# A change to a kernel

A Trainium2 kernel in raw Bass. Each change is traced through the code before it is run; then its result is given, and at the end why.

## The inputs

From the reference program:

~~~python
D_MODEL = 1024
BATCH = 1
SEQ = 1024
DEPTH = 1
CHUNK = 64
N_META = 16
EPS = 1e-6
POOL_GROUPS = 4
POOL_WINDOWS = (2, 4, 8, 16)
POOL_WIDTH = D_MODEL // 4
POOL_GDIM = POOL_WIDTH // POOL_GROUPS
CONV_WIDTH = D_MODEL // 4
CONV_KSIZE = 31
FOX_HEADS = 8
FOX_HEAD_DIM = 64
FOX_WIDTH = FOX_HEADS * FOX_HEAD_DIM
Q_BLOCK = 128
N_BRANCH = 3
IN_SPLITS = (POOL_WIDTH, CONV_WIDTH, CONV_WIDTH, FOX_WIDTH, FOX_WIDTH, FOX_WIDTH, FOX_HEADS, N_BRANCH * D_MODEL)
N_IN = sum(IN_SPLITS)
N_GROUPS = 4
EXPERTS_PER_GROUP = 4
N_EXPERTS = N_GROUPS * EXPERTS_PER_GROUP
TOP_K = 2
EXPERT_HIDDEN = D_MODEL // 4
MAX_STREAM_OFFSET = 4096
D_RNN = D_MODEL
LRU_BLOCK_W = 256
LRU_BLOCKS = D_RNN // LRU_BLOCK_W
CONV_W = 4
LRU_C = 8.0
MLA_HEADS = 16
V_HEAD = D_MODEL // MLA_HEADS
QK_NOPE = 64
QK_ROPE = 32
QK_HEAD = QK_NOPE + QK_ROPE
Q_LORA = 768
KV_LORA = 256
ROPE_THETA = 10000.0
N_BRANCH_2 = 2
IN_SPLITS_2 = (D_RNN, D_RNN, Q_LORA, KV_LORA, QK_ROPE, N_BRANCH_2 * D_MODEL)
def setup_inputs(seed=0):
    out = dict(first_inputs(seed))
    for name, value in second_inputs(seed + 1).items():
        if name != "x":
            out[name + "_2"] = value
    return out
def setup_inputs(seed=0):
    import zlib
    import numpy as np
    out = dict(_drawn_inputs(seed))
    spreads = {}
    factors = {'router_g_b': 3.791,
     'router_e_b': 6.258,
     'lru_ba_2': 54.642,
     'lru_bx_2': 33.655,
     'q_a_g_2': 4.033,
     'kv_a_g_2': 3.708,
     'q_norm_g_2': 4.871,
     'k_norm_g_2': 4.809,
     'router_group_b_2': 17.303,
     'router_expert_b_2': 13.926}
    for name, (base, spread) in spreads.items():
        noise = np.random.default_rng([zlib.crc32(name.encode()), seed]).standard_normal(out[name].shape)
        drawn = base * np.exp(spread * noise) if base else spread * noise
        out[name] = __import__('jax').numpy.asarray(drawn.astype(out[name].dtype))
    for name, factor in factors.items():
        out[name] = (out[name] * factor).astype(out[name].dtype)
    return out
~~~

## The kernel

This version passes the check below. Parts that the changes do not touch are left out, as marked.

~~~python
from contextlib import ExitStack, contextmanager
import concourse.bass as bass
from concourse import mybir
F32 = mybir.dt.float32
F32R = mybir.dt.float32r
BF16 = mybir.dt.bfloat16
I32 = mybir.dt.int32
U32 = mybir.dt.uint32
ALU = mybir.AluOpType
ACT = mybir.ActivationFunctionType
AX = mybir.AxisListType
P = 128
D = 1024
KD = D // P
S = 1024
NT = S // P
META = 16
BANK = 512
HALVES = [(0, BANK), (BANK, S)]
# ... lines 20 to 24 left out
H1, DH = 8, 64
T1 = S + META
AT_A, AT_BV, AT_Q, AT_K, AT_BG = 0, 2, 4, 8, 12
# ... lines 28 to 38 left out
ONE_ROW = 96
class Steps:
    def __init__(self, eng, sem):
        self.eng, self.sem, self.total, self.base, self.n = eng, sem, 0, 0, 0
# ... lines 43 to 46 left out
    def enter(self, i, per):
        self.base, self.n = i * per + self.total, 0
    def leave(self, passes, per):
        assert self.n == per, (self.n, per)
        self.total += passes * per
        self.base, self.n = self.total, 0
class Stage:
    def __init__(self, nc, name, ctx):
        self.nc, self.name, self.ctx, self.sems = nc, name, ctx, []
    def sb(self, name, shape, dt=F32):
        return self.ctx.enter_context(self.nc.sbuf_tensor(f"{self.name}_{name}", shape, dt))
    def ps(self, name, shape=(P, BANK), dt=F32):
        return self.ctx.enter_context(self.nc.psum_tensor(f"{self.name}_{name}", list(shape), dt))
    def banks(self, name, n):
        return [self.ps(f"{name}{i}") for i in range(n)]
    def sem(self, name):
        s = self.nc.alloc_semaphore(f"{self.name}_{name}")
        self.sems.append(s)
        return s
    def sem_n(self, name, n=2):
        return [self.sem(f"{name}{i}") for i in range(n)]
# ... lines 68 to 70 left out
        st = Stage(nc, name, ctx)
# ... lines 72 to 77 left out
        last = pe.matmul(out, lhsT, rhs, start=(n == 0), stop=(n == len(pairs) - 1))
# ... lines 79 to 87 left out
def split(eng, own, raw, high, low, step=False):
# ... lines 89 to 97 left out
def constants(nc, st0, rows):
    ident = st0.sb("ident", [P, P])
# ... lines 100 to 116 left out
    with stage(nc, "const") as st:
# ... lines 118 to 120 left out
        s_rows = st.sem("rows_loaded")
# ... lines 122 to 124 left out
        with nc.Block() as block:
            @block.vector
            def _(dve):
# ... lines 128 to 140 left out
                g, at, _ = where["qk_g"]
# ... lines 142 to 172 left out
    for name, (g, at, n) in where.items():
        out[name] = cols[g][:, at:at + n]
    g, at, _ = where["qk_g"]
    out["qk_g"] = cols[g][:, at:at + 2]
    g, at, n = where["latent_g"]
    assert where["kv_a_g"][:2] == (g, at + n) and where["k_g"][:2] == (where["qk_g"][0], where["qk_g"][1] + 1)
    out["latent_g"] = cols[g][:, at:at + (QL + KVL) // P]
    return dict(ident=ident, identb=identb, ones=ones, zeros=zeros,
                causal=(causal_qk, causal_kq), chunk=(chunk_qk, chunk_kq)), out
def norm_to_features(nc, cst, name, load, g_row, uT, first, prefetch):
    n = len(load)
    R = 4
    with stage(nc, name) as st:
# ... lines 186 to 188 left out
        ss = st.sb("sums", [P, n])
        ms = st.sb("mean", [P, n])
        root = st.sb("root", [P, n])
        inv = st.sb("inverse", [P, n])
        turn = [st.banks(f"turn{q}_", 2) for q in range(2)]
        s_g = st.sem("gain_loaded")
        s_pre = st.sem("prefetched")
        s_x = st.sem_n("x_loaded", R)
        s_sum = st.sem("sums_ready")
        s_mean = st.sem("mean_ready")
        s_root = st.sem("root_ready")
        s_inv = st.sem("inverse_ready")
# ... lines 201 to 204 left out
        with nc.Block() as block:
# ... lines 206 to 218 left out
            def halves(t):
                rows = load[t][1]
                at = first + sum(r for _, r in load[:t])
                for h in range(2):
                    src = turn[t % 2][h][:].rearrange("p (c t) -> p c t", c=4)[:, :, 0:rows]
# ... lines 224 to 246 left out
            def _(dve):
# ... lines 248 to 253 left out
                for t in range(n + 1):
                    if t < n:
                        rows = load[t][1]
                        at = slice(t, t + 1)
# ... lines 258 to 284 left out
def project_features(nc, name, w, c0, runs, uT, pieces, out, spill=(), along=None):
    src = chunked(w)
    npc = len(pieces)
    share = [(npc + 1) // 2, npc // 2]
    with stage(nc, name) as st:
        raw = [st.sb(f"raw{p}", [P, KD, P]) for p in range(2)]
# ... lines 291 to 304 left out
        with nc.Block() as block:
            @block.sync
            def _(sp):
                def load(i, f, o):
                    for p in range(2):
                        at = f * P + (c0 + P * p)
# ... lines 311 to 349 left out
            def copy_out(eng, e):
                for p in range(2):
                    eng.sem_inc(s_free[e][p], share[e])
                def copies(i, f, o):
                    for p in range(2):
                        for n in range(e, npc, 2):
                            a, b = pieces[n]
                            eng.wait_ge(s_acc[p], npc * i + n + 2)
                            dst = out[:, bass.ds(o + p, 1), a:b].rearrange("p a t -> p (a t)")
                            if e:
                                ins = eng.copy(dst, acc[p][n][:, 0:b - a])
                            else:
                                ins = eng.tensor_copy(dst, acc[p][n][:, 0:b - a])
                            ins.then_inc(s_free[e][p], 1)
                passes(eng, copies)
# ... lines 365 to 376 left out
def forget_sums(raw, bias, uT, neg_f):
    def along(st):
# ... lines 379 to 387 left out
        s_out = st.sem("sums_stored")
# ... lines 389 to 422 left out
def mixers_and_projections(nc, cst, col, pool_w, w_in, runs, uT, pT, v):
    src = chunked(w_in)
# ... lines 425 to 429 left out
    with stage(nc, "mixers") as st:
# ... lines 431 to 438 left out
        raw = [st.sb(f"raw{p}", [P, KD, P]) for p in range(2)]
# ... lines 440 to 451 left out
        s_v = st.sem("v_ready")
# ... lines 453 to 475 left out
        with nc.Block() as block:
            @block.sync
            def _(sp):
# ... lines 479 to 482 left out
                def load(i, f, o, _):
                    for p in range(2):
                        at = f * P + P * p
                        sp.wait_ge(s_w, 2 * i + p + 1)
                        sp.dma_start(raw[p][:], src[:, :, bass.ds(at, P)]).then_inc(s_raw[p], 16)
                passes(sp, load)
                for c in range(VC):
                    sp.wait_ge(s_w, QK + c + 1)
                    sp.dma_start(raw[c % 2][:], src[:, :, C_V1 + c * P:C_V1 + (c + 1) * P]).then_inc(s_raw[c % 2], 16)
            @block.gpsimd
            def _(pool):
                own = Steps(pool, st.sem("pool_step"))
                pool.sem_inc(s_w, 2)
                def split_weights(i, f, o, _):
                    own.enter(i, 4)
# ... lines 498 to 501 left out
                own.leave(passes(pool, split_weights), 4)
# ... lines 503 to 508 left out
            def _(act):
                for c in range(NCH):
                    act.activation(pT[:, AT_BG + c, :], pT[:, AT_BG + c, :], ACT.Sigmoid).then_inc(s_sig, 1)
                act.sem_inc(s_free, NPC)
                def copies(i, f, o, factor):
                    for p in range(2):
                        for n, (a, b) in enumerate(PIECES1):
                            act.wait_ge(s_acc, NPC * (2 * i + p) + n + 1 + 2 * NPC)
                            dst = pT[:, bass.ds(o + p, 1), a:b].rearrange("p c t -> p (c t)")
                            act.activation(dst, acc[n][:, 0:b - a], ACT.Copy, scale=factor).then_inc(s_free, 1)
                passes(act, copies)
                def norm_step(c):
                    if c == 1:
                        for k in range(NCH):
                            for h, (a, b) in enumerate(HALVES):
                                act.wait_ge(s_cent, 2 * k + h + 1)
                                act.activation(sq[:, k, a:b], y[:, k, a:b], ACT.Square).then_inc(s_sq, 1)
                    if c == 2:
                        for h, (a, b) in enumerate(HALVES):
# ... lines 528 to 535 left out
                for c in range(VC + 1):
                    if c < VC:
                        for n, (a, b) in enumerate(PIECES1):
# ... lines 539 to 541 left out
                            act.copy(vT[c % 2][:, a:b], acc[n][:, 0:b - a]).then_inc(s_free, 1)
                    if c:
                        for n, (t, m, rows) in enumerate(groups):
                            act.wait_ge(s_turn, len(groups) * (c - 1) + n + 1)
                            act.copy(v[0:rows, t:t + m, (c - 1) * P:c * P],
                                     turned[n][0:rows, 0:m * P].rearrange("p (t d) -> p t d", t=m)).then_inc(s_v, 1)
                    norm_step(c)
            @block.vector
            def _(dve):
# ... lines 551 to 554 left out
                for c in range(NCH):
# ... lines 556 to 561 left out
                    for half, s in enumerate((s2, s4)):
                        r = slice(GD * half, GD * half + GD)
                        last = dve.scalar_tensor_tensor(
                            out=diff[r, c, :], in0=s[r, META:T1], scalar=1.0 / WINDOWS[2 * c + half],
                            in1=x[r, META:T1], op0=ALU.mult, op1=ALU.subtract)
# ... lines 567 to 571 left out
                dve.sem_inc(s_glu, 1)
                for j in range(TAPS):
                    for c in range(NCH):
                        w = col["conv_w"][:, NCH * j + c:NCH * j + c + 1]
                        x = glu[:, c, j:j + S]
                        if j == 0:
                            ins = dve.tensor_scalar(y[:, c, :], x, w, col["conv_b"][:, c:c + 1], ALU.mult, ALU.add)
                        else:
                            dve.wait_ge(s_y, NCH * (j - 1) + c + 1)
                            ins = dve.scalar_tensor_tensor(out=y[:, c, :], in0=x, scalar=w, in1=y[:, c, :],
                                                           op0=ALU.mult, op1=ALU.add)
                        ins.then_inc(s_y, 1)
                for c in range(NCH):
                    for h, (a, b) in enumerate(HALVES):
# ... lines 586 to 589 left out
                for c in range(NCH):
                    for h, (a, b) in enumerate(HALVES):
                        dve.tensor_tensor(y[:, c, a:b], y[:, c, a:b], ps[0][h][:], ALU.subtract).then_inc(s_cent, 1)
                for h, (a, b) in enumerate(HALVES):
                    dve.wait_ge(s_var, h + 1)
                    dve.tensor_scalar(rt[:, a:b], ps[0][h][:], EPS, None, ALU.add).then_inc(s_eps, 1)
                for h, (a, b) in enumerate(HALVES):
                    dve.wait_ge(s_root, h + 1)
                    dve.reciprocal(rt[:, a:b], rt[:, a:b]).then_inc(s_eps, 1)
# ... lines 599 to 602 left out
            def _(pe):
                pe.sem_inc(s_acc, 2 * NPC)
# ... lines 605 to 614 left out
                for k in range(NCH):
                    pe.wait_ge(s_diff, 2 * k + 2)
                    for h, (a, b) in enumerate(HALVES):
                        pe.matmul(ps[k][h][:], pw[:, k, :], diff[:, k, a:b], start=True, stop=True).then_inc(s_pool, 1)
                def norm_step(c):
                    if c == 1:
# ... lines 621 to 623 left out
                        for h, (a, b) in enumerate(HALVES):
                            products(pe, ps[0][h][:], [(mean_w[:], y[:, k, a:b]) for k in range(NCH)]).then_inc(s_mean, 1)
                    if c == 2:
                        for h, (a, b) in enumerate(HALVES):
                            pe.wait_ge(s_sq, NCH + h + 1)
                            pe.wait_ge(s_cent, NCH + h + 1)
                            products(pe, ps[0][h][:], [(mean_w[:], sq[:, k, a:b]) for k in range(NCH)]).then_inc(s_var, 1)
                for c in range(VC + 1):
                    if c < VC:
                        pe.wait_ge(s_w, QK + c + 3)
                        for n, (a, b) in enumerate(PIECES1):
                            pe.wait_ge(s_free, NPC * (QK + c) + n + 1)
                            split_products(pe, acc[n][:, 0:b - a],
                                           [([w[:, k, :] for w in wb[c % 2]], [u[:, k, a:b] for u in uT])
                                            for k in range(KD)]).then_inc(s_acc, 1)
                    if c:
                        pe.wait_ge(s_free, NPC * (QK + c + 1))
                        if c == 1:
                            pe.wait_ge(s_ev, 2 * NCH)
                        for n, (t, m, rows) in enumerate(groups):
                            if c > 1:
                                pe.wait_ge(s_v, len(groups) * (c - 2) + n + 1)
                            for q in range(m):
                                last = pe.transpose(turned[n][0:rows, q * P:(q + 1) * P],
                                                    vT[(c - 1) % 2][:, (t + q) * P:(t + q) * P + rows], cst["ident"][:])
                            last.then_inc(s_turn, 1)
                    norm_step(c)
def attention(nc, cst, name, heads, off, dq, masks, load_head, loads, v, oT, bias_row, prefetch=None):
# ... lines 652 to 659 stand in the diff
    for i in range(NT):
        end = off + P * (i + 1)
        maxima += [(i, n, a, min(b, end)) for n, (a, b) in enumerate(zip(cuts, cuts[1:])) if a < end]
    units = []
    for n, (a, b) in enumerate(HALVES):
        for t in range(NK):
            d0 = P * t - off
            if d0 < b:
# ... lines 668 to 694 stand in the diff
        s_row = st.sem_n("max_row_loaded")
        s_v = st.sem_n("v_copied")
        s_mx = st.sem("max_scores_ready")
        s_mxfree = st.sem("max_bank_free")
        s_nm = st.sem("neg_max_ready")
        s_nmt = st.sem("neg_max_turned")
        s_rows = st.sem("neg_rows_ready")
# ... lines 702 to 786 stand in the diff
                        ins = pe.matmul(out[0:rows, c0 - a:c1 - a], cst["identb"][:, 0:rows],
# ... lines 788 to 905 stand in the diff
    starts = [sum(kk[:b]) for b in range(NB)]
    NU = 2 * NB
    CREDIT = 2 * NU
    with stage(nc, "merge1") as st:
        raw = [st.sb(f"raw{q}", [P, KD, P]) for q in range(2)]
        wg = [[st.sb(f"wg_{n}{b}", [P, KD, P], F32R) for n in ("high", "low")] for b in range(NB)]
        wy = [st.sb(f"wy{p}", [P, sum(kk), P]) for p in range(2)]
        sg = [st.sb(f"gate{b}", [P, BANK]) for b in range(NB)]
        pr = [st.sb(f"gated{b}", [P, BANK]) for b in range(NB)]
        ps_g, ps_y = st.banks("gates", NB), st.banks("branch", NB)
        s_raw = st.sem_n("gate_w_loaded")
        s_w = st.sem_n("branch_w_loaded")
        s_go = st.sem("may_load")
        s_split = st.sem("gate_w_split")
        s_gy = st.sem("unit_ready")
        s_sg = st.sem("gate_ready")
        s_done = st.sem("unit_used")
        with nc.Block() as block:
            @block.sync
            def _(sp):
                gsrc = w_in[:, C_G1:C_G1 + NB * D].rearrange("(c p) (b n) -> b p c n", p=P, b=NB)
                with sp.Fori(0, KD // 2) as i:
                    for p in range(2):
                        m = P * (2 * i + p)
                        for b in range(NB):
                            u = NB * p + b
                            sp.wait_ge(s_split, 2 * NB * i + u + 1)
                            sp.dma_start(raw[u % 2][:], gsrc[b, :, :, bass.ds(m, P)]).then_inc(s_raw[u % 2], 16)
                            if b == 0:
                                sp.wait_ge(s_gy, NU * (2 * i + p + 1))
                                sp.sem_inc(s_go, 1)
                                for n in range(NB):
                                    sp.dma_start(wy[p][:, starts[n]:starts[n] + kk[n], :],
                                                 chunked(outs[n])[:, :, bass.ds(m, P)]).then_inc(s_w[p], 16)
            @block.gpsimd
            def _(pool):
                own = Steps(pool, st.sem("pool_step"))
                pool.sem_inc(s_split, 2)
                with pool.Fori(0, KD // 2) as i:
                    own.enter(i, 2 * 2 * NB)
                    for p in range(2):
                        for b in range(NB):
                            u = NB * p + b
                            pool.wait_ge(s_raw[u % 2], 16 * NB * i + 16 * (u // 2) + 16)
                            pool.wait_ge(s_gy, NU * (2 * i + p + 1) + NB + b + 1)
                            split(pool, own, raw[u % 2][:], wg[b][0][:], wg[b][1][:], True).then_inc(s_split, 1)
                own.leave(KD // 2, 2 * 2 * NB)
            @block.tensor
            def _(pe):
                pe.sem_inc(s_gy, CREDIT)
                with pe.Fori(0, KD // 2) as i:
                    for p in range(2):
                        for h, (a, z) in enumerate(HALVES):
                            for b, (of, n) in enumerate(branch):
                                pe.wait_ge(s_done, NU * (2 * i + p) + NB * h + b + 1)
# ... lines 961 to 969 left out
            def _(act):
                with act.Fori(0, KD // 2) as i:
                    for p in range(2):
                        for u in range(NU):
                            act.wait_ge(s_gy, NU * (2 * i + p) + u + 1 + CREDIT)
                            act.activation(sg[u % NB][:], ps_g[u % NB][:], ACT.Sigmoid).then_inc(s_sg, 1)
            @block.vector
            def _(dve):
                own = Steps(dve, st.sem("dve_step"))
                dve.sem_inc(s_done, NB)
                per = 2 * 2 * (NB - 1)
                with dve.Fori(0, KD // 2) as i:
                    own.enter(i, per)
                    for p in range(2):
                        for h, (a, z) in enumerate(HALVES):
                            dst = mergedT[:, bass.ds(2 * i + p, 1), a:z].rearrange("p c t -> p (c t)")
                            for b in range(NB):
                                g = NU * (2 * i + p) + NB * h + b
                                dve.wait_ge(s_sg, g + 1)
                                dve.tensor_tensor(pr[b][:], ps_y[b][:], sg[b][:], ALU.mult).then_inc(s_done, 1)
                                dve.wait_ge(s_done, g + 1 + NB)
                                if b:
                                    own(dve.tensor_tensor(dst if b == NB - 1 else pr[0][:], pr[0][:], pr[b][:],
                                                          ALU.add))
                own.leave(KD // 2, per)
def output_and_router(nc, cst, name, mergedT, w_o, resid, g_row, routers, biases, h_out, v_out, logits):
    NL = NG + routers[1].shape[1]
    R_X = 4
    with stage(nc, name) as st:
        raw = [st.sb(f"raw{q}", [P, D]) for q in range(2)]
# ... lines 1000 to 1008 left out
        ss, ms, rt, inv = (st.sb(n, [P, NT]) for n in ("sums", "mean", "root", "inverse"))
# ... lines 1010 to 1012 left out
        s_raw = st.sem_n("w_loaded")
# ... lines 1014 to 1017 left out
        s_x = st.sem_n("resid_loaded", R_X)
# ... lines 1019 to 1023 left out
        s_inv = st.sem("inverse_ready")
        s_v = st.sem("v_ready")
# ... lines 1026 to 1029 left out
        s_sv = st.sem_n("v_stored")
        s_sh = st.sem_n("h_stored", R_X)
        with nc.Block() as block:
            @block.sync
            def _(sp):
# ... lines 1035 to 1040 left out
                with nc.allow_non_contiguous_dma(reason="router columns"):
                    sp.dma_start(wr[:, :, 0:NG], chunked(routers[0])).then_inc(s_r, 16)
                    sp.dma_start(wr[:, :, NG:], chunked(routers[1])).then_inc(s_r, 16)
                    sp.dma_start(br[:, 0:NG], biases[0].to_broadcast((P, NG))).then_inc(s_r, 16)
                    sp.dma_start(br[:, NG:], biases[1].to_broadcast((P, NL - NG))).then_inc(s_r, 16)
                    sp.dma_start(g[:], g_row.to_broadcast((P, D))).then_inc(s_r, 16)
                for t in range(NT):
                    sp.wait_ge(s_h, 2 * t + 2)
                    sp.dma_start(h_out[t * P:(t + 1) * P, :], x[:, t % R_X, :]).then_inc(s_sh[t % R_X], 16)
                    sp.wait_ge(s_v, t + 1)
# ... lines 1051 to 1060 left out
            def _(pe):
                def project_first():
                    pe.wait_ge(s_m, 2)
                    for k in range(KD):
                        pe.wait_ge(s_w, k + 1)
                        for t in range(2):
                            for h, (a, b) in enumerate(HALVES):
# ... lines 1068 to 1074 left out
                def project(t):
                    pe.wait_ge(s_m, t + 1)
                    for h, (a, b) in enumerate(HALVES):
# ... lines 1078 to 1169 left out
def route_tokens(nc, cst, name, experts, logits, r):
    E, EG, NB = experts, experts // NG, block_count(experts)
    BIG = 1e30
    with stage(nc, name) as st:
# ... lines 1174 to 1183 left out
        count, nb, ends = (st.sb(n, [P, E]) for n in ("count", "nb", "ends"))
# ... lines 1185 to 1192 left out
        s_exp = st.sem("exponent")
# ... lines 1194 to 1304 left out
def run_experts(nc, cst, name, experts, w1, w3, w2, v_d, y_d, r):
    NB = block_count(experts)
    KH = HID // P
    HK = KD // 2
    with stage(nc, name) as st:
        shape = [[P, 2, HK, HID], [P, 2, HK, HID], [P, KH, D]]
        raw, hi, lo = ([[st.sb(f"w{n}{j}_{p}", shape[j], dt) for j in range(3)] for p in range(2)]
# ... lines 1312 to 1322 left out
        s_hi = [st.sem(f"w{j}_high_ready") for j in range(3)]
        s_lo = [st.sem(f"w{j}_low_ready") for j in range(3)]
# ... lines 1325 to 1346 left out
        with nc.Block() as block:
# ... lines 1348 to 1512 left out
            def _(dve):
# ... lines 1514 to 1517 left out
                def rest_of_rows(i, p):
                    for h in range(2):
                        dve.wait_ge(s_xh, 2 * (2 * i + p) + h + 1)
                        at = [t[:, HK * h:HK * (h + 1), :].rearrange("p c t -> p (c t)") for t in xT[p]]
# ... lines 1522 to 1556 left out
def combine(nc, name, r, h_d, y_d, g_row, out_d):
    with stage(nc, name) as st:
# ... lines 1559 to 1562 left out
        ss, ms, rt, inv = (st.sb(n, [P, NT]) for n in ("sums", "mean", "root", "inverse"))
# ... lines 1564 to 1566 left out
        s_sum = st.sem("summed")
        s_ss, s_ms, s_rt, s_inv, s_out = (st.sem(n) for n in ("sum_ready", "mean_ready", "root_ready",
                                                             "inverse_ready", "out_ready"))
# ... lines 1570 to 1619 left out
def recurrent_branch(nc, cst, col, w_in, wa, wx, uT, mergedT, scratch):
# ... lines 1621 to 1623 left out
    CW = 4
# ... lines 1625 to 1631 left out
    src = chunked(w_in)
    with stage(nc, "rnn") as st:
        raw = [st.sb(f"raw{j}", [P, KD, P]) for j in range(2)]
# ... lines 1635 to 1657 left out
        with nc.Block() as block:
# ... lines 1659 to 1743 left out
            def _(dve):
                own = Steps(dve, st.sem("dve_step"))
                TT, TS, STT = dve.tensor_tensor, dve.tensor_scalar, dve.scalar_tensor_tensor
# ... lines 1747 to 1810 left out
def rotations_and_rotated_key(cst, raw, pos_i, g, tables, uT, kpe):
# ... lines 1812 to 1818 left out
    def along(st):
# ... lines 1820 to 1850 left out
        def vector(dve):
            own = Steps(dve, s_step)
            TT, TS, STT = dve.tensor_tensor, dve.tensor_scalar, dve.scalar_tensor_tensor
# ... lines 1854 to 1878 left out
def queries_keys_values(nc, cst, col, w_uq, w_ukv, lat, inv_l, kpe, tables, q_d, k_d, v):
    NQ, NKV = QL // P, KVL // P
    half = ROPE // 2
    QU, KU = H2 * QKH // BANK, H2 * (QKN + VH) // BANK
    NU = QU + KU
# ... lines 1884 to 1890 left out
        ss, ms, rt, iv = ([st.sb(f"{n}{i}", [P, H2]) for i in range(2)] for n in ("sums", "mean", "root", "inverse"))
# ... lines 1892 to 1907 left out
        s_out = st.sem("out_ready")
# ... lines 1909 to 2064 left out
def first_block(nc, cst, col, a, x2_d):
# ... lines 2066 to 2070 left out
    with stage(nc, "block1") as st:
        logits = st.sb("logits", [P, NT, NG + NE1])
        with ExitStack() as inner:
            def sb(name, shape, dt=F32):
                return inner.enter_context(nc.sbuf_tensor(name, shape, dt))
# ... lines 2076 to 2091 left out
            def load_head(sp, p, j, q_aug, k_aug, sem):
                rows = slice(DH * p, DH * p + DH)
                sp.dma_start(q_aug[0:DH, :], pT[rows, bass.ds(AT_Q + j, 1), META:T1].rearrange("p c t -> p (c t)")).then_inc(sem, 16)
                sp.dma_start(k_aug[0:DH, :], pT[rows, bass.ds(AT_K + j, 1), :].rearrange("p c t -> p (c t)")).then_inc(sem, 16)
                sp.dma_start(k_aug[DH:DH + 1, :], negf_d[bass.ds(2 * j + p, 1), :]).then_inc(sem, 16)
# ... lines 2097 to 2108 left out
def second_block(nc, cst, col, a, x_d, out):
# ... lines 2110 to 2115 left out
    with stage(nc, "block2") as st:
        logits = st.sb("logits", [P, NT, NG + NE2])
        mem = ExitStack()
        oT = lat = mem.enter_context(nc.sbuf_tensor("latents_then_oT2", [P, KD, S], F32))
        v_mem = ExitStack()
        v = v_mem.enter_context(nc.sbuf_tensor("v2_tokens", [P, NT, H2 * VH], F32))
        with ExitStack() as latent_mem:
            def sb(name, shape, dt=F32):
                return latent_mem.enter_context(nc.sbuf_tensor(name, shape, dt))
# ... lines 2125 to 2145 left out
            def load_head(sp, p, j, q_aug, k_aug, sem):
                for dst, src in ((q_aug, q_d), (k_aug, k_d)):
                    sp.dma_start(dst[0:QKH, :], src[bass.ds(2 * j + p, 1)].rearrange("a r s -> (a r) s")).then_inc(sem, 16)
# ... lines 2149 to 2167 left out
    rows = [(n, row_of(ap, ap.shape[0] // P), ap.shape[0] // P, P) for n, ap in vectors]
# ... lines 2169 to 2172 left out
        cst, col = constants(nc, st, rows)
# ... lines 2174 to 2187 left out
~~~

## The check

Each version is built for the chip and then run in the instruction-level simulator with its race detector on. The run must end, and the outputs must be finite and agree with the reference within bounds. A version can fail by a data race, a semaphore race, a deadlock, NaN or inf, wrong values, a read of memory that it has not written, or a refusal by the build. The simulator fills memory that was never written with NaN and refuses most reads of bytes that still belong to an earlier tile.

## Change 1, to the kernel above

~~~diff
--- before.py
+++ after.py
@@ -652,8 +652,8 @@
     mask_qk, mask_kq = masks
     T = S + off
     NK = -(-T // P)
-    k_max = dq + bias_row
-    k_all = ONE_ROW + 1
+    one_row = dq + bias_row
+    k_all = one_row + 1
     cuts = [0] + [c for c in (off + P * (BANK // P - (1 if off else 0)),
                               off + P * (2 * (BANK // P) - (1 if off else 0))) if c < T] + [T]
     maxima = []
@@ -668,27 +668,31 @@
                 units.append((n, t, max(a, d0), (max(a, d0), min(b, d0 + P)) if d0 + P > a else None))
     NM, NU = len(maxima), len(units)
     NPC = len(cuts) - 1
-    R_M, R_P = 2, 4
-    R_S = 3 if NU % 3 == 0 else 2
-    PER_UNIT, FIRST = 2, 1
-    TURN_AT = FIRST + -(-NM // PER_UNIT) + 1
-    assert NM % R_M == 0 and NU % R_S == 0 and 2 * NU % R_P == 0 and TURN_AT < NU
+    ends = [[u for u in range(NU) if units[u][0] == n][-1] for n in range(2)]
+    R_M, R_S, R_P, R_H = 2, 3, 2 if off else 3, 3
+    PER_UNIT, FIRST = 2, 2
+    TURN_AT = FIRST + -(-NM // PER_UNIT)
+    HIGH_AT = 7
+    INV1_AT, OUT1_AT, INV0_AT = 3, NM // 2 + 2, NM - 2
+    assert TURN_AT < NU - 1 and ends[0] + 2 < NU
+    inv_d = nc.dram_tensor(f"{name}_inverse", (2, 2, BANK), F32).ap()
     with stage(nc, name) as st:
-        raw = [st.sb("q", [k_all, S]), st.sb("k", [k_all, T])]
-        hi = [[st.sb(f"{n}_hi{p}", [k_all, w], F32R) for p in range(2)] for n, w in (("q", S), ("k", T))]
-        lo = [[st.sb(f"{n}_lo{p}", [k_all, w], F32R) for p in range(2)] for n, w in (("q", S), ("k", T))]
-        v_aug = [st.sb(f"v{p}", [P, NK, P]) for p in range(2)]
+        raw = [[st.sb(f"{n}{p}", [k_all, w]) for n, w in (("q", S), ("k", T))] for p in range(2)]
+        hi = [[st.sb(f"{n}_hi{p}", [k_all, w], F32R) for n, w in (("q", S), ("k", T))] for p in range(R_H)]
+        lo = [[st.sb(f"{n}_lo{p}", [k_all, w], F32R) for n, w in (("q", S), ("k", T))] for p in range(2)]
+        v_aug = [st.sb(f"v{p}", [P, NK, DH + 1]) for p in range(2)]
         probs = [st.sb(f"probs{r}", [P, BANK]) for r in range(R_P)]
         pm = st.sb("piece_max", [P, NT, NPC])
         nm = [st.sb(f"neg_max{p}", [P, NT]) for p in range(2)]
         nm_rows = [st.sb(f"neg_rows{p}", [NT, P], F32R) for p in range(2)]
-        inv = st.sb("inverse", [DH, BANK])
+        un = [st.sb(f"unscaled{n}", [DH + 1, BANK]) for n in range(2)]
+        sums = [st.sb(f"sums{n}", [P, BANK // P]) for n in range(2)]
         ps_m = st.banks("max", R_M)
         ps_s = st.banks("scores", R_S)
         ps_o = st.banks("out", 2)
         ps_t = st.ps("turned")
         s_init = st.sem("initialised")
-        s_load = st.sem("head_loaded")
+        s_load = st.sem_n("head_loaded")
         s_pre = st.sem("prefetched")
         s_hi = st.sem("high_ready")
         s_lo = st.sem("low_ready")
@@ -702,85 +706,115 @@
         s_sc = st.sem("scores_ready")
         s_exp = st.sem("probs_ready")
         s_pv = st.sem("probs_used")
-        s_outfree = st.sem_n("out_bank_free")
+        s_un = st.sem("out_copied")
+        s_sum = st.sem_n("sums_loaded")
+        s_inv = st.sem("sums_inverted")
+        s_keep = st.sem("inverse_stored")
+        s_wide = st.sem_n("inverse_spread")
+        s_out = st.sem("out_ready")
+        def out_slot(h, n):
+            r = DH * (h % 2)
+            return oT[r:r + DH, h // 2, HALVES[n][0]:HALVES[n][1]]
         with nc.Block() as block:
             @block.sync
             def _(sp):
+                def row_of_maxima(h):
+                    sp.wait_ge(s_rows, h + 1)
+                    sp.dma_start(hi[h % R_H][0][one_row:one_row + 1, :].bitcast(F32),
+                                 nm_rows[h % 2][:].bitcast(F32)).then_inc(s_row[h % 2], 16)
+                def inverse_of(h, n):
+                    k = 2 * h + n + 1
+                    keep = inv_d[h % 2, n]
+                    sp.wait_ge(s_un, k)
+                    sp.dma_start(sums[n][:], un[n][DH:DH + 1, :]).then_inc(s_sum[n], 16)
+                    sp.wait_ge(s_inv, k)
+                    sp.dma_start(keep.rearrange("(p f) -> p f", p=P), sums[n][:]).then_inc(s_keep, 16)
+                    sp.wait_ge(s_keep, 16 * k)
+                    sp.dma_start(out_slot(h, n), keep.rearrange("(a f) -> a f", a=1).to_broadcast((DH, BANK))
+                                 ).then_inc(s_wide[n], 16)
                 sp.wait_ge(s_init, 1)
-                def row_of_maxima(h, p):
-                    sp.wait_ge(s_rows, h + 2)
-                    sp.dma_start(hi[0][p][ONE_ROW:ONE_ROW + 1, :].bitcast(F32), nm_rows[p][:].bitcast(F32)).then_inc(s_row[p], 16)
-                load_head(sp, 0, 0, raw[0], raw[1], s_load)
-                sp.wait_ge(s_lo, 2)
-                load_head(sp, 1, 0, raw[0], raw[1], s_load)
-                row_of_maxima(0, 0)
-                def pair(j, last):
-                    row_of_maxima(2 * j + 1, 1)
-                    if prefetch:
+                load_head(sp, 0, 0, raw[0][0], raw[0][1], s_load[0])
+                sp.wait_ge(s_init, 2)
+                load_head(sp, 1, 0, raw[1][0], raw[1][1], s_load[1])
+                row_of_maxima(0)
+                for h in range(heads):
+                    if h + 2 < heads:
+                        p = h % 2
+                        sp.wait_ge(s_lo, 2 * h + 2)
+                        load_head(sp, p, h // 2 + 1, raw[p][0], raw[p][1], s_load[p])
+                    if h:
+                        inverse_of(h - 1, 1)
+                    inverse_of(h, 0)
+                    if h + 1 < heads:
+                        row_of_maxima(h + 1)
+                    if prefetch and h % 2:
                         for dst, src in prefetch:
-                            sp.dma_start(dst(j), src(j)).then_inc(s_pre, 16)
-                    if not last:
-                        sp.wait_ge(s_lo, 2 * (2 * j + 2))
-                        load_head(sp, 0, j + 1, raw[0], raw[1], s_load)
-                        row_of_maxima(2 * j + 2, 0)
-                        sp.wait_ge(s_lo, 2 * (2 * j + 3))
-                        load_head(sp, 1, j + 1, raw[0], raw[1], s_load)
-                with sp.Fori(0, heads // 2 - 1) as j:
-                    pair(j, False)
-                pair(heads // 2 - 1, True)
+                            sp.dma_start(dst(h // 2), src(h // 2)).then_inc(s_pre, 16)
+                inverse_of(heads - 1, 1)
                 if prefetch:
                     sp.wait_ge(s_pre, 16 * len(prefetch) * heads // 2)
             @block.gpsimd
             def _(pool):
                 own = Steps(pool, st.sem("pool_step"))
-                for r in raw:
-                    own(pool.memset(r[64:k_all, :], 0.0))
-                if bias_row:
-                    own(pool.memset(raw[0][DH:DH + 1, :], 1.0))
-                own(pool.memset(raw[1][ONE_ROW:ONE_ROW + 1, :], 1.0))
-                pool.sem_inc(s_init, 1)
-                for p in range(2):
-                    own(pool.memset(v_aug[p][:, :, DH:P], 1.0))
-                def copy_v(p, j):
+                def copy_v(h):
+                    if h >= 2:
+                        pool.wait_ge(s_pv, NU * (h - 1))
                     for t in range(NK):
                         rows = min(P, T - P * t)
-                        at = bass.ds((2 * j + p) * DH, DH)
-                        last = pool.tensor_copy(v_aug[p][0:rows, t, 0:DH], v[0:rows, t, at])
-                    last.then_inc(s_v[p], 1)
+                        last = pool.tensor_copy(v_aug[h % 2][0:rows, t, 0:DH], v[0:rows, t, h * DH:(h + 1) * DH])
+                    last.then_inc(s_v[h % 2], 1)
+                def split_low(h):
+                    if h >= 2:
+                        pool.wait_ge(s_sc, NU * (h - 1))
+                    for n, rows in enumerate((one_row, k_all)):
+                        pool.wait_ge(s_hi, 2 * h + n + 1)
+                        pool.tensor_tensor(lo[h % 2][n][0:rows, :], raw[h % 2][n][0:rows, :],
+                                           hi[h % R_H][n][0:rows, :].bitcast(F32), ALU.subtract).then_inc(s_lo, 1)
+                for q, k in raw:
+                    if bias_row:
+                        own(pool.memset(q[dq:dq + 1, :], 1.0))
+                    own(pool.memset(k[dq:k_all, :], 1.0))
+                    pool.sem_inc(s_init, 1)
                 for p in range(2):
-                    copy_v(p, 0)
-                with pool.Fori(0, heads // 2 - 1) as j:
-                    for p in range(2):
-                        pool.wait_ge(s_pv, NU * (2 * j + p + 1) + R_P)
-                        copy_v(p, j + 1)
+                    own(pool.memset(v_aug[p][:, :, DH:DH + 1], 1.0))
+                split_low(0)
+                copy_v(0)
+                for h in range(1, heads):
+                    split_low(h)
+                    copy_v(h)
             @block.tensor
             def _(pe):
-                pe.sem_inc(s_pv, R_P)
-                def max_piece(h, p, m):
+                def max_piece(h, m):
                     i, n, a, b = maxima[m]
-                    pe.wait_ge(s_mxfree, NM * h + m + 1)
-                    out = ps_m[m % R_M]
+                    g = NM * h + m
+                    if g >= R_M:
+                        pe.wait_ge(s_mxfree, g - R_M + 1)
+                    out = ps_m[g % R_M]
                     d = off + P * i
-                    ins = pe.matmul(out[:, 0:b - a], hi[0][p][0:k_max, P * i:P * i + P],
-                                    hi[1][p][0:k_max, a:b], start=True, stop=True)
+                    q, k = hi[h % R_H]
+                    ins = pe.matmul(out[:, 0:b - a], q[0:one_row, P * i:P * i + P], k[0:one_row, a:b],
+                                    start=True, stop=True)
                     if a <= d < b:
                         ins = pe.matmul(out[:, d - a:d - a + P], cst["identb"][:], mask_qk[:],
                                         start=False, stop=True, skip_group_check=True)
                     ins.then_inc(s_mx, 1)
-                def turn_maxima(h, p):
+                def turn_maxima(h):
                     pe.wait_ge(s_nm, h + 1)
-                    pe.wait_ge(s_rows, h + 1)
-                    pe.transpose(ps_t[0:NT, 0:P], nm[p][:], cst["ident"][:]).then_inc(s_nmt, 1)
-                def scores(h, p, u):
+                    if h:
+                        pe.wait_ge(s_rows, h)
+                    pe.transpose(ps_t[0:NT, 0:P], nm[h % 2][:], cst["ident"][:]).then_inc(s_nmt, 1)
+                def scores(h, u):
                     n, t, first, masked = units[u]
                     a, b = HALVES[n]
+                    g = NU * h + u
                     rows = min(P, T - P * t)
-                    pe.wait_ge(s_exp, NU * h + u + 1)
-                    out = ps_s[u % R_S]
+                    if g >= R_S:
+                        pe.wait_ge(s_exp, g - R_S + 1)
+                    out = ps_s[g % R_S]
                     ks, qs = slice(P * t, P * t + rows), slice(first, b)
+                    (qh, kh), (ql, kl) = hi[h % R_H], lo[h % 2]
                     ins = products(pe, out[0:rows, first - a:b - a],
-                                   [(hi[1][p][:, ks], hi[0][p][:, qs]), (hi[1][p][:, ks], lo[0][p][:, qs]),
-                                    (lo[1][p][:, ks], hi[0][p][:, qs])])
+                                   [(kh[:, ks], qh[:, qs]), (kh[:, ks], ql[:, qs]), (kl[:, ks], qh[:, qs])])
                     if masked:
                         c0, c1 = masked
                         m0 = c0 - (P * t - off)
@@ -788,118 +822,111 @@
                                         mask_kq[:, m0:m0 + c1 - c0],
                                         start=False, stop=True, skip_group_check=True)
                     ins.then_inc(s_sc, 1)
-                def values(h, p, u):
+                def values(h, u):
                     n, t, first, _ = units[u]
                     a, b = HALVES[n]
+                    g = NU * h + u
                     rows = min(P, T - P * t)
-                    if t == 0:
-                        pe.wait_ge(s_outfree[n], h + 1)
-                    pe.wait_ge(s_exp, NU * h + u + 1 + R_S)
-                    pr = probs[(NU * p + u) % R_P]
-                    pe.matmul(ps_o[n][:, first - a:b - a], v_aug[p][0:rows, t, :], pr[0:rows, first - a:b - a],
+                    if t == 0 and h:
+                        pe.wait_ge(s_un, 2 * (h - 1) + n + 1)
+                    pe.wait_ge(s_exp, g + 1)
+                    pe.matmul(ps_o[n][0:DH + 1, first - a:b - a], v_aug[h % 2][0:rows, t, :],
+                              probs[g % R_P][0:rows, first - a:b - a],
                               start=(t == 0), stop=True, skip_group_check=True).then_inc(s_pv, 1)
-                def head(h, j, p, last):
-                    pe.wait_ge(s_row[p], 16 * j + 16)
-                    pe.wait_ge(s_v[p], j + 1)
+                pe.wait_ge(s_hi, 2)
+                for m in range(NM):
+                    max_piece(0, m)
+                turn_maxima(0)
+                for h in range(heads):
+                    pe.wait_ge(s_row[h % 2], 16 * (h // 2) + 16)
+                    pe.wait_ge(s_v[h % 2], h // 2 + 1)
                     pe.wait_ge(s_lo, 2 * h + 2)
                     for u in range(R_S - 1):
-                        scores(h, p, u)
+                        scores(h, u)
                     for u in range(NU):
                         if u + R_S - 1 < NU:
-                            scores(h, p, u + R_S - 1)
-                        if not last:
+                            scores(h, u + R_S - 1)
+                        if h + 1 < heads:
                             if u == FIRST:
                                 pe.wait_ge(s_hi, 2 * h + 4)
                             for m in range(PER_UNIT * (u - FIRST), PER_UNIT * (u - FIRST + 1)):
                                 if 0 <= m < NM:
-                                    max_piece(h + 1, 1 - p, m)
+                                    max_piece(h + 1, m)
                             if u == TURN_AT:
-                                turn_maxima(h + 1, 1 - p)
-                        values(h, p, u)
-                pe.wait_ge(s_hi, 2)
-                for m in range(NM):
-                    max_piece(0, 0, m)
-                turn_maxima(0, 0)
-                with pe.Fori(0, heads // 2 - 1) as j:
-                    head(2 * j, j, 0, False)
-                    head(2 * j + 1, j, 1, False)
-                last = heads // 2 - 1
-                head(2 * last, last, 0, False)
-                head(2 * last + 1, last, 1, True)
+                                turn_maxima(h + 1)
+                        values(h, u)
             @block.scalar
             def _(act):
-                act.sem_inc(s_exp, R_S)
-                def split_high(h, p, n):
-                    if n == 0:
-                        act.wait_ge(s_load, 16 * loads * (h + 1))
-                    rows = ONE_ROW if n == 0 else k_all
-                    act.copy(hi[n][p][0:rows, :], raw[n][0:rows, :]).then_inc(s_hi, 1)
-                def head(h, p, last):
+                def split_high(h):
+                    act.wait_ge(s_load[h % 2], 16 * loads * (h // 2 + 1))
+                    for n, rows in enumerate((one_row, k_all)):
+                        act.copy(hi[h % R_H][n][0:rows, :], raw[h % 2][n][0:rows, :]).then_inc(s_hi, 1)
+                def copy_out(h, n):
+                    act.wait_ge(s_pv, NU * h + ends[n] + 1)
+                    if h:
+                        act.wait_ge(s_out, 2 * (h - 1) + n + 1)
+                    act.copy(un[n][:], ps_o[n][0:DH + 1, :]).then_inc(s_un, 1)
+                split_high(0)
+                split_high(1)
+                for h in range(heads):
                     for u, (n, t, first, _) in enumerate(units):
                         a, b = HALVES[n]
+                        g = NU * h + u
                         rows = min(P, T - P * t)
-                        act.wait_ge(s_sc, NU * h + u + 1)
-                        act.wait_ge(s_pv, NU * h + u + 1)
-                        act.activation(probs[(NU * p + u) % R_P][0:rows, first - a:b - a],
-                                       ps_s[u % R_S][0:rows, first - a:b - a], ACT.Exp).then_inc(s_exp, 1)
-                        if u in (0, 1) and not last:
-                            split_high(h + 1, 1 - p, u)
-                split_high(0, 0, 0)
-                split_high(0, 0, 1)
-                with act.Fori(0, heads // 2 - 1) as j:
-                    head(2 * j, 0, False)
-                    head(2 * j + 1, 1, False)
-                head(heads - 2, 0, False)
-                head(heads - 1, 1, True)
+                        act.wait_ge(s_sc, g + 1)
+                        if g >= R_P:
+                            act.wait_ge(s_pv, g - R_P + 1)
+                        act.activation(probs[g % R_P][0:rows, first - a:b - a],
+                                       ps_s[g % R_S][0:rows, first - a:b - a], ACT.Exp).then_inc(s_exp, 1)
+                        if u == 1 and h:
+                            copy_out(h - 1, 1)
+                        if u == ends[0] + 2:
+                            copy_out(h, 0)
+                        if u == HIGH_AT and h + 2 < heads:
+                            split_high(h + 2)
+                copy_out(heads - 1, 1)
             @block.vector
             def _(dve):
                 own = Steps(dve, st.sem("dve_step"))
                 own(dve.memset(pm[:], 3.0 * MASKED))
                 for p in range(2):
-                    own(dve.memset(lo[0][p][ONE_ROW:k_all, :].bitcast(F32), 0.0))
-                own.leave(1, 3)
-                dve.sem_inc(s_rows, 1)
-                dve.sem_inc(s_mxfree, R_M)
-                for n in range(2):
-                    dve.sem_inc(s_outfree[n], 1)
-                def maxima_of(h, j, p, lag):
+                    own(dve.memset(lo[p][0][dq:k_all, :].bitcast(F32), 0.0))
+                def invert(h, n):
+                    dve.wait_ge(s_sum[n], 16 * h + 16)
+                    dve.reciprocal(sums[n][:], sums[n][:]).then_inc(s_inv, 1)
+                def scale_out(h, n):
+                    dve.wait_ge(s_wide[n], 16 * h + 16)
+                    dst = out_slot(h, n)
+                    dve.tensor_tensor(dst, un[n][0:DH, :], dst, ALU.mult).then_inc(s_out, 1)
+                def maxima_of(h):
                     for m, (i, n, a, b) in enumerate(maxima):
-                        dve.wait_ge(s_mx, NM * h + m + 1)
-                        dve.tensor_reduce(pm[:, i, n:n + 1], ps_m[m % R_M][:, 0:b - a], AX.X,
+                        g = NM * h + m
+                        dve.wait_ge(s_mx, g + 1)
+                        dve.tensor_reduce(pm[:, i, n:n + 1], ps_m[g % R_M][:, 0:b - a], AX.X,
                                           ALU.max).then_inc(s_mxfree, 1)
-                    dve.wait_ge(s_mxfree, NM * h + NM + R_M)
-                    dve.tensor_reduce(nm[p][:], pm[:], AX.X, ALU.max, negate=True).then_inc(s_nm, 1)
-                    for n in range(2):
-                        rows = ONE_ROW if n == 0 else k_all
-                        dve.wait_ge(s_hi, 2 * h + n + 1)
-                        dve.tensor_tensor(lo[n][p][0:rows, :], raw[n][0:rows, :],
-                                          hi[n][p][0:rows, :].bitcast(F32), ALU.subtract).then_inc(s_lo, 1)
+                        if m == INV1_AT and h >= 2:
+                            invert(h - 2, 1)
+                        if m == OUT1_AT and h >= 2:
+                            scale_out(h - 2, 1)
+                        if m == INV0_AT and h:
+                            invert(h - 1, 0)
+                    dve.wait_ge(s_mxfree, NM * h + NM)
+                    dve.tensor_reduce(nm[h % 2][:], pm[:], AX.X, ALU.max, negate=True).then_inc(s_nm, 1)
                     dve.wait_ge(s_nmt, h + 1)
-                    if lag:
-                        dve.wait_ge(s_row[p], 16 * j)
-                    dve.tensor_copy(nm_rows[p][:], ps_t[0:NT, 0:P]).then_inc(s_rows, 1)
-                def out_of(h, j, p):
-                    for n, (a, b) in enumerate(HALVES):
-                        end = [u for u in range(NU) if units[u][0] == n][-1]
-                        dve.wait_ge(s_pv, NU * h + end + 1 + R_P)
-                        own(dve.reciprocal(inv[:], ps_o[n][DH:P, :]))
-                        dst = oT[DH * p:DH * p + DH, bass.ds(j, 1), a:b].rearrange("p a t -> p (a t)")
-                        dve.tensor_tensor(dst, ps_o[n][0:DH, :], inv[:], ALU.mult).then_inc(s_outfree[n], 1)
-                        dve.wait_ge(s_outfree[n], h + 2)
-                maxima_of(0, 0, 0, False)
-                def pair(j, first, last):
-                    maxima_of(2 * j + 1, j, 1, not first)
-                    out_of(2 * j, j, 0)
-                    if not last:
-                        maxima_of(2 * j + 2, j + 1, 0, True)
-                    out_of(2 * j + 1, j, 1)
-                pair(0, True, False)
-                own.leave(1, 4)
-                with dve.Fori(1, heads // 2 - 1) as j:
-                    own.enter(j - 1, 4)
-                    pair(j, False, False)
-                own.leave(heads // 2 - 2, 4)
-                pair(heads // 2 - 1, False, True)
+                    if h >= 2:
+                        dve.wait_ge(s_row[h % 2], 16 * (h // 2))
+                    dve.tensor_copy(nm_rows[h % 2][:], ps_t[0:NT, 0:P]).then_inc(s_rows, 1)
+                maxima_of(0)
+                for h in range(heads):
+                    if h + 1 < heads:
+                        maxima_of(h + 1)
+                    else:
+                        invert(h - 1, 1)
+                        scale_out(h - 1, 1)
+                        invert(h, 0)
+                    scale_out(h, 0)
+                invert(heads - 1, 1)
+                scale_out(heads - 1, 1)
 def merge_branches(nc, w_in, outs, uT, branch, mergedT):
     NB = len(outs)
     kk = [n for _, n in branch]
~~~

### Trace

1. Diff in order.
- Hunk 1: `one_row = dq + bias_row`, `k_all = one_row + 1` replace the fixed row 96.
- Hunk 2: rings R_M 2, R_S 3, R_P 2 or 3, R_H 3; unit positions; DRAM `inv_d`; `raw` doubled, `hi` tripled, `v_aug` narrowed to 65 columns, new `un` and `sums`, `s_load` paired.
- Hunk 3: new semaphores, `out_slot`; sync, gpsimd and PE programs unrolled over heads; split_low moves from vector to gpsimd; credits removed.
- Hunk 4: PE head loop, scalar program (`split_high` two heads ahead, `copy_out`), vector program (`invert`, `scale_out`, initial memsets).

2. Shapes.
- Block 1: off=16, dq=64 (DH 64); its `load_head` writes a bias row at row 64, so one_row=65, k_all=66. T=1040, NK=9, cuts 0/400/912/1040, NM = 3·1+4·2+3 = 14, NU = 5+9 = 14, TURN_AT = 9 < 13, ends = [4, 13].
- Block 2: off=0, dq=96, one_row=96, k_all=97, NM=12, NU=12, TURN_AT=8 < 11, ends = [3, 11].
- PSUM takes 2+3+2+1 = 8 banks, which is all of them. The SBUF total cannot be formed, because the surrounding buffers are left out.

3. Do the rings reuse safely without credits? `max_piece` with g=2 waits s_mxfree 1, a middle g=20 waits 19, both the reduction of the previous user. `scores` waits `g - R_S + 1` exponentials: g=3 waits 1, the reader of that bank. `probs`: exp g waits s_pv g−R_P+1, the matmul that used the slot. These close.

4. Can the new `hi` ring be overwritten early? `split_high(h + 2)` writes slot (h+2)%3 = (h−1)%3 after exp u=7 of head h, which waited s_sc NU·h+8. PE issued every matmul of head h−1 before that, and the Trainium skill's TensorE page says matmuls start and complete in program order. PE also waited s_lo 2h+2, so gpsimd's reads of head h−1 are finished. For `lo`, `split_low(h)` waits s_sc NU·(h−1), the end of head h−2. `raw` is reloaded only after s_lo 2h+2, which follows both s_hi increments. These close.

5. Does the inverse path keep order and progress? Vector inverts in the order (0,0), (0,1), (1,0), …, (7,0), (7,1): `maxima_of(1)` does (0,0), `maxima_of(2)` does (0,1) then (1,0), and the tail does (6,1), (7,0), (7,1). This matches sync's `k = 2 * h + n + 1`. In block 2, `invert(h,0)` sits after m=10, issued by PE at u=7; the sums come from `copy_out(h,0)` on scalar after u=5, needing values(3). PE at u=8 waits s_nm, which follows. `copy_out(h-1,1)` needs `scale_out(h-2,1)`, done within `maxima_of(h)` during head h−1. No cycle appears. Block 1 has copy_out at u=6 and invert after m=12 at u=8, the same shape.

6. Are `un`, `sums` and `inv_d` reused safely? `copy_out(h,n)` waits s_out for (h−1,n), after vector read rows 0–63; the DMA of row 64 ended before the invert. `sums[n]` is reloaded after sync waited s_keep. `inv_d[h%2,n]` is rewritten after s_inv for (h,n), which follows `scale_out(h-2,n)` and its s_wide wait. These close.

7. Is each new operand legal? `k[dq:k_all]` starts at 64 or 96, and row 65 is reached only by a DMA or inside a tile from partition 0. gpsimd touches only SBUF. Scalar's `un` copy is from PSUM to SBUF. Next is
`dst = out_slot(h, n)` and
`dve.tensor_tensor(dst, un[n][0:DH, :], dst, ALU.mult)`.
`out_slot` gives `r = DH * (h % 2)` and `oT[r:r + DH, ...]`. For h=0 both inputs start at partition 0. For h=1, in0 is `un[0][0:64]` starting at 0 and in1 is `oT[64:128, 0, 0:512]` starting at 64. `un` is made by `st.sb`; block 2's `oT` is an `nc.sbuf_tensor`, and the DMA in `inverse_of` writes `out_slot`, which DMA could not do in PSUM. So both inputs are SBUF tensors in quadrants 0 and 2.

8. Does the removed code have the same form? It multiplied `ps_o[n][0:DH, :]`, in PSUM, by `inv[:]`, so only one input was SBUF and the odd-head row offset was on the output alone. Elsewhere, the mixers' `in0=s[r, ...]`, `in1=x[r, ...]` use one slice for both. The change newly makes unequal input starts.

9. What follows from it? The Trainium skill's VectorE page states that the compiler back end compares the SBUF inputs' start partitions of `tensor_tensor` and refuses the instruction with NCC_IBIR297 when they differ. Start 0 against start 64 differs. The instruction is emitted for each odd head and both halves in each block, on every build. No printed line avoids it.

10. Is the moved subtraction ordered with vector's memset? Vector runs `own(dve.memset(lo[p][0][dq:k_all, :]...))`, rows 64–65 in block 1. gpsimd's `split_low(0)` writes `lo[0][0][0:65]`, row 64 included. It waits only s_hi, from scalar, which waits s_load, from sync, which waits s_init, from gpsimd. No vector increment is in that chain, and vector's own steps are waited on only by vector. Formerly vector did both writes. So row 64 has two unordered writers, for p=0 and p=1 alike; if the memset lands last it also loses the low part. Block 2 has memset row 96 against rows 0–95, which do not overlap. This is a second fault, met only when the simulator runs.

11. Row 65 of `lo`'s q side is read by `scores` after s_row, which follows vector's `s_rows` and so the memsets; row 65 of `hi` comes from the DMA. `v_aug` column 64 is set to one before `copy_v`. Nothing unwritten is read there.

12. Weighing: the rings, counts and inverse path close. The unequal starts in `scale_out` are certain and are met at the build; the unordered row 64 writes would be reported only in the run. The forecast is a refusal at the build, with the data race next should the build let the operand through.

Verdict before the run: the build refuses it (chance of passing: 5 in 100).

### Result

The version failed with a data race.

~~~text
RaceCondition: Single-core race (core 0)
WRITE(fox_q_lo0) without proper synchronization with prior op WRITE(fox_q_lo0) which is DVE instruction #173, but this WRITE is only synchronized with DVE instructions through #171.
Prior Instruction I-4297 : DVE Memset wait:S[fox_dve_step]>=1 out=[dt.float32@fox_q_lo0_set+65536:[[1024, 2], [1, 1024]]] mode=Const constant=0  update:S[fox_dve_step]++1
Current Instruction I-2666 :  PL TensorTensor wait:S[fox_high_ready]>=1 out=[dt.float32r@fox_q_lo0_set:[[1024, 65], [1, 1024]]] in=[dt.float32@fox_q0_set:[[1024, 65], [1, 1024]], dt.float32@fox_q_hi0_set:[[1024, 65], [1, 1024]]] op=AluOpType.subtract  update:S[fox_low_ready]++1
~~~

## Trying a fix

Step 10 found this: the prior write is vector's memset of `fox_q_lo0` from row 64 (offset 65536 at 1024 per row, 2 rows), and the current one is gpsimd's 65-row subtract waiting only `fox_high_ready`. Gpsimd should do both memsets itself, behind `own`.

~~~diff
--- before.py
+++ after.py
@@ -778,4 +778,5 @@
                 for p in range(2):
                     own(pool.memset(v_aug[p][:, :, DH:DH + 1], 1.0))
+                    own(pool.memset(lo[p][0][dq:k_all, :].bitcast(F32), 0.0))
                 split_low(0)
                 copy_v(0)
@@ -890,6 +891,4 @@
                 own = Steps(dve, st.sem("dve_step"))
                 own(dve.memset(pm[:], 3.0 * MASKED))
-                for p in range(2):
-                    own(dve.memset(lo[p][0][dq:k_all, :].bitcast(F32), 0.0))
                 def invert(h, n):
                     dve.wait_ge(s_sum[n], 16 * h + 16)
~~~

Both `lo` memsets now finish on gpsimd before `split_low(0)`, and `s_lo` carries that order to the matmuls. No tile or cross-engine count changes. The run reached the simulator, so the unequal starts in `scale_out` passed this build. Left-out prefetch destinations or a later race could still fail the run. A pass is likely. Chance of passing: 77 in 100.

The patched version passed the check.

The run confirms that the race on `fox_q_lo0` is gone and that no other shows; nothing was run on a chip. The patch cures the fault: gpsimd now makes both writes of the shared row, the memset first. "Both `lo` memsets now finish on gpsimd before `split_low(0)`" rests on the left-out lines of `Steps`; the message agrees with it, since vector's memset there waits for `fox_dve_step` and then increments it. The patched version keeps `scale_out`, whose inputs start at partitions 0 and 64 for odd heads.

## Why change 1 failed

Two engines' writes to the same bytes need a wait, or a chain of waits through other engines, that puts one after the other. Before the change none was needed: vector did both, and `lo[0][p][ONE_ROW:k_all, :]` began at row 96, where the subtraction's rows ended.

On a chip the values would likely survive (not run): `memset(q[dq:dq+1, :], 1.0)` makes the shared row's low part 1.0 − 1.0 = 0, which the memset also writes.

The trace in hindsight. Step 9 set the forecast. It took `dve.tensor_tensor(dst, un[n][0:DH, :], dst, ALU.mult)`, with starts 0 and 64, for a certain refusal under the Trainium skill's VectorE page (NCC_IBIR297). The failing version reached the race detector, and the patched version passes with that instruction kept. The page speaks of the compiler back end, and this check's build did not make that refusal; what a chip would do with it was not run.

Step 10 found the real pair, but step 12 ranked it second. Step 10's "Formerly vector did both writes" leaves out that the rows were also disjoint. A late memset would not lose "the low part" either: in block 1 the printed `load_head` writes only `q_aug[0:DH, :]` of the query, so the row keeps its 1.0 and its low part is zero.

Step 7's "row 65 is reached only by a DMA or inside a tile from partition 0" is also false: the memsets of `k[dq:k_all, :]` and `lo[p][0][dq:k_all, :]` reach it from partition 64. Nothing in the forecast rested on it. Nor did it rest on step 1's "`hi` tripled", which miscounts: `hi` goes from two tiles for each operand to three.

To carry over. When a change leaves two engines writing one tile, because a range grew or a write moved, intersect the two row ranges for each shape. Where they overlap, look for a wait or a chain of waits that orders the writes, even if both would write the same value.
